# Ordering of the scratch tiles in ScalarE's sum-of-squares pass over the output rows (`rows_square`) of a hybrid attention and pooling layer

A Trainium2 kernel in raw Bass, reviewed for correctness before it was run.

## The reference

~~~python
import math
import jax, jax.numpy as jnp
from jax import lax
import numpy as np
D_MODEL = 2048
BATCH = 1
SEQ = 512
DEPTH = 1
CHUNK = 64
D_MIX = D_MODEL
SB_HEADS = 8
SB_HEAD_DIM = 128
D_SB = SB_HEADS * SB_HEAD_DIM
POOL_WINDOWS = (2, 4, 8, 16)
POOL_GROUPS = len(POOL_WINDOWS)
D_POOL = D_MIX - D_SB
POOL_GROUP = D_POOL // POOL_GROUPS
D_IN = 4 * D_SB + 2 * D_POOL
Q_BLOCK = 128
EPS = 1e-6
kernel_name = "hybrid_stickbreak_pool_block"
def _rmsnorm(x, gain):
    x32 = x.astype(jnp.float32)
    y = x32 * lax.rsqrt(jnp.mean(x32 * x32, axis=-1, keepdims=True) + EPS)
    return (y * gain.astype(jnp.float32)).astype(x.dtype)
def _stick_breaking(q, k, v):
    b, h, s, dh = q.shape
    nb = s // Q_BLOCK
    scale = 1.0 / math.sqrt(dh)
    k_pos = jnp.arange(s, dtype=jnp.int32)
    q_blocks = q.reshape(b, h, nb, Q_BLOCK, dh).transpose(2, 0, 1, 3, 4)
    starts = jnp.arange(nb, dtype=jnp.int32) * Q_BLOCK
    def block(args):
        q_blk, start = args
        q_pos = start + jnp.arange(Q_BLOCK, dtype=jnp.int32)
        z = jnp.einsum('bhqd,bhkd->bhqk', q_blk, k,
                       preferred_element_type=jnp.float32) * scale
        mask = k_pos[None, :] < q_pos[:, None]
        log_keep = jnp.where(mask, jax.nn.log_sigmoid(-z), 0.0)
        log_after = lax.cumsum(log_keep, axis=3, reverse=True) - log_keep
        a = jnp.where(mask, jnp.exp(jax.nn.log_sigmoid(z) + log_after), 0.0)
        return jnp.einsum('bhqk,bhkd->bhqd', a.astype(v.dtype), v)
    out = lax.map(block, (q_blocks, starts))
    return out.transpose(1, 2, 0, 3, 4).reshape(b, h, s, dh)
def _multiscale_pool(u, w_pool, pool_scale):
    b, s, _ = u.shape
    u32 = u.astype(jnp.float32)
    c = jnp.cumsum(u32, axis=1)
    t = jnp.arange(s, dtype=jnp.int32)
    outs = []
    for g, w in enumerate(POOL_WINDOWS):
        sl = slice(g * POOL_GROUP, (g + 1) * POOL_GROUP)
        cg = c[:, :, sl]
        lag = jnp.pad(cg[:, :s - w], ((0, 0), (w, 0), (0, 0)))
        count = jnp.minimum(t + 1, w).astype(jnp.float32)[None, :, None]
        mixed = (cg - lag) / count - u32[:, :, sl]
        outs.append(jnp.einsum('bsc,cd->bsd', mixed, w_pool[g].astype(jnp.float32)))
    y = jnp.concatenate(outs, axis=-1) * pool_scale.astype(jnp.float32)
    return y.astype(u.dtype)
def setup_inputs(seed: int = 0) -> dict:
    key = jax.random.key(seed)
    ks = jax.random.split(key, 8)
    x = jax.random.normal(ks[0], (BATCH, SEQ, D_MODEL), jnp.float32)
    pre_norm_gain = 1.0 + 0.05 * jax.random.normal(ks[1], (DEPTH, D_MODEL), jnp.float32)
    w_in = jax.random.normal(ks[2], (DEPTH, D_MODEL, D_IN), jnp.float32) * D_MODEL ** -0.5
    w_pool = jax.random.normal(ks[3], (DEPTH, POOL_GROUPS, POOL_GROUP, POOL_GROUP), jnp.float32) * POOL_GROUP ** -0.5
    pool_scale = 1.0 + 0.1 * jax.random.normal(ks[4], (DEPTH, D_POOL), jnp.float32)
    w_out = jax.random.normal(ks[5], (DEPTH, D_MIX, D_MODEL), jnp.float32) * D_MIX ** -0.5
    post_norm_gain = 1.0 + 0.05 * jax.random.normal(ks[6], (DEPTH, D_MODEL), jnp.float32)
    return {"x": x, "pre_norm_gain": pre_norm_gain, "w_in": w_in, "w_pool": w_pool,
            "pool_scale": pool_scale, "w_out": w_out, "post_norm_gain": post_norm_gain}
def reference(x, pre_norm_gain, w_in, w_pool, pool_scale, w_out, post_norm_gain):
    b, s, _ = x.shape
    split_at = [D_SB, 2 * D_SB, 3 * D_SB, 4 * D_SB, 4 * D_SB + D_POOL]
    h = x
    for layer in range(DEPTH):
        hn = _rmsnorm(h, pre_norm_gain[layer])
        proj = jnp.einsum('bsd,de->bse', hn, w_in[layer])
        q, k, v, g_a, u_b, g_b = jnp.split(proj, split_at, axis=-1)
        def heads(t):
            return t.reshape(b, s, SB_HEADS, SB_HEAD_DIM).transpose(0, 2, 1, 3)
        y_a = _stick_breaking(heads(q), heads(k), heads(v))
        y_a = y_a.transpose(0, 2, 1, 3).reshape(b, s, D_SB) * jax.nn.silu(g_a)
        y_b = _multiscale_pool(u_b, w_pool[layer], pool_scale[layer]) * jax.nn.silu(g_b)
        mix = jnp.concatenate([y_a, y_b], axis=-1)
        out = jnp.einsum('bse,ed->bsd', mix, w_out[layer])
        h = h + _rmsnorm(out, post_norm_gain[layer])
    return h
_drawn_inputs = setup_inputs
def setup_inputs(seed=0):
    import zlib
    import numpy as np
    out = dict(_drawn_inputs(seed))
    spreads = {}
    factors = {}
    for name, (base, spread) in spreads.items():
        noise = np.random.default_rng([zlib.crc32(name.encode()), seed]).standard_normal(out[name].shape)
        drawn = base * np.exp(spread * noise) if base else spread * noise
        out[name] = __import__('jax').numpy.asarray(drawn.astype(out[name].dtype))
    for name, factor in factors.items():
        out[name] = (out[name] * factor).astype(out[name].dtype)
    return out
~~~

## The kernel before

This version failed with a data race:

~~~text
RaceCondition: Single-core race (core 0)
WRITE(gate_work) without proper synchronization with prior op WRITE(gate_work) which is Activation instruction #475, but this WRITE is only synchronized with Activation instructions through #470.
Prior Instruction I-1578 : ACT Activation wait:S[rows_done]>=1 out=[dt.float32@gate_work_set:[[512, 128], [1, 512]], dt.float32@out_ss_set:[[16, 128], [1, 1]]] in=[dt.float32@ps_set+2048:[[4096, 128], [1, 512]], 0, 1, 0] func=ActivationFunctionType.Square  update:S[rows_squared]++1
Current Instruction I-1582 : ACT Activation wait:S[rows_done]>=3 out=[dt.float32@gate_work_set:[[512, 128], [1, 512]], dt.float32@out_ss_set+8:[[16, 128], [1, 1]]] in=[dt.float32@ps_set+3072:[[4096, 128], [1, 512]], 0, 1, 0] func=ActivationFunctionType.Square  update:S[rows_squared]++1
~~~

Parts that the change does not touch are left out, as marked.

~~~python
from contextlib import ExitStack
import concourse.bass as bass
from concourse import mybir
F32 = mybir.dt.float32
F32R = mybir.dt.float32r
ACT = mybir.ActivationFunctionType
ALU = mybir.AluOpType
AX_X = mybir.AxisListType.X
P = 128
BANK = 512
SEQ = 512
D = 2048
KT = D // P
HEADS = 8
HD = 128
D_SB = HEADS * HD
GROUPS = 4
WINDOWS = (2, 4, 8, 16)
MAX_WINDOW = WINDOWS[-1]
TT = SEQ // P
CHUNK = 2048
KC = CHUNK // BANK
KK = KT // KC
PER_HEAD = 5
HEAD_CHUNKS = PER_HEAD * HEADS
OUT_CHUNKS = (D // BANK) * KK
SCALE = float(HD) ** -0.5
EPS = 1e-6
WIDTH = [SEQ - P * b for b in range(TT)]
START = [0, BANK, 2 * BANK, BANK + WIDTH[1]]
TRI_COLS = sum(WIDTH)
PRODUCTS = 7
A11, R1, S2, S4, S3, A12, A22 = range(PRODUCTS)
HALF = SEQ // 2
KH = KT // 2
OPERAND = KH * HALF
QUARTER = KH * P
UNITS = HEAD_CHUNKS // 2
UNIT_KINDS = PER_HEAD
LAST_UNIT = UNITS - 1
V_STEPS = KT
V_ORDER = [k + half for k in range(KH) for half in (0, KH)]
STEPS = V_STEPS + PRODUCTS * UNITS
RAW_SLOTS = 7
HI_SLOTS = 3
X_SLOTS = 4
ROLE = [[2, 6, 0, 4, 3, 5, 1]]
# ... lines 48 to 50 left out
OUT_KK = (0, 2, 3, 1)
MIX_ORDER = (0, 1, 2, 3, 8, 9, 10, 11, 12, 13, 4, 5, 6, 14, 15, 7)
OUT_HALVES = 2 * OUT_CHUNKS
ROW_HALVES = 2 * TT
OUT_SLOTS = 4
# ... lines 56 to 73 left out
TURN = slot_turns()
def hybrid_layer(nc, xT, x, pre_gain, w_v, w_heads, w_pool, pool_scale, w_out, post_gain, out):
    with ExitStack() as ctx:
        def sb(name, shape, dt=F32, scope=ctx):
            return scope.enter_context(nc.sbuf_tensor(name, shape, dt))
        def sem(name):
            return ctx.enter_context(nc.semaphore(name))
        rstd_dram = nc.dram_tensor("rstd_dram", (SEQ,), F32, kind="Internal").ap()
# ... lines 82 to 150 left out
        ps = ctx.enter_context(nc.psum_tensor("ps", [P, 8 * BANK], F32))
# ... lines 152 to 154 left out
        Y = 3
        ACC = 4
        POOL = 6
        V_BANK = ((ACC, ACC + 1, 2, 0), (1, Y, POOL, POOL + 1))
        def product_bank(g):
            a = (ACC + g % 2) * BANK
            return ps[:, a:a + HALF]
        def rows_bank(dc, s):
            return bank((ACC if dc % 2 == 0 else 0) + s)
        gain_loaded = sem("gain_loaded")
        scale_loaded = sem("scale_loaded")
# ... lines 166 to 234 left out
        o_chunk_done = sem("o_chunk_done")
        rows_done = sem("rows_done")
        rows_free = sem("rows_free")
        rows_squared = sem("rows_squared")
        out_summed = sem("out_summed")
        out_ms_ready = sem("out_ms_ready")
        out_rstd_ready = sem("out_rstd_ready")
        final_done = sem("final_done")
        POOL_CONSTS = 4
        FINAL_PIECES = 2
# ... lines 245 to 372 left out
        def _(act):
# ... lines 374 to 456 left out
                        a_hi_raw(q)
                        a_hi_sum(q, R1)
                    if part == 1:
                        a_hi_sum(q, S2)
                        a_hi_sum(q, S3)
                    if part == 2:
                        a_hi_sum(q, S4)
            act.wait_ge(rstd_ready, 1)
            v_drain(0, 0)
            v_drain(0, 1)
            def copy_out(u, p):
                act.wait_ge(step_done, step_of(u, p) + 1)
                src = product_bank(step_of(u, p))
                if p == 0:
                    if u % UNIT_KINDS in (2, 4):
                        act.wait_ge(v_ready, u // UNIT_KINDS * 2 + u % UNIT_KINDS // 2)
                    act.activation(p0_copy(u), src, ACT.Copy).then_inc(copied, 1)
                elif p == 1:
                    if u > 0:
                        act.wait_ge(combined, 3 * u)
                    act.activation(p1_neg[:, :], src, ACT.Copy, scale=-1.0).then_inc(copied, 1)
                elif p == 2:
                    act.activation(p2_neg[:, :], src, ACT.Copy, scale=-1.0).then_inc(copied, 1)
                else:
                    act.activation(unit_tiles(u)[0][:, HALF:SEQ], src, ACT.Copy).then_inc(copied, 1)
            def k_hi_of(h, u):
                act.wait_ge(combined, 3 * u + 2)
                act.activation(k_hi[:, :], k_raw[:, :], ACT.Copy).then_inc(qk_hi_done, 1)
            def q_hi_of(h, u):
                act.wait_ge(combined, 3 * u + 3)
                act.wait_ge(copied, 4 * u + 4)
                act.activation(q_hi[:, :], q_raw[:, :], ACT.Copy, scale=SCALE).then_inc(qk_hi_done, 1)
            def softplus_exp(h):
                act.wait_ge(scores_done, h + 1)
                act.activation(tri[:, :], scores, ACT.Abs).then_inc(z_abs, 1)
                act.wait_ge(z_abs, h + 1)
                act.activation(tri[:, :], tri[:, :], ACT.Exp, scale=-1.0).then_inc(z_exp, 1)
            def softplus_ln(h):
                act.wait_ge(z_exp, h + 1)
                act.activation(tri[:, :], tri[:, :], ACT.Ln, bias=1.0).then_inc(z_ln, 1)
            def softplus_hi_of(h):
                act.wait_ge(softplus_masked, 2 * h + 2)
                if h % 2 == 1:
                    act.wait_ge(pool_done, h + 1)
                act.activation(tri_hi[:, :], tri[:, :], ACT.Copy).then_inc(softplus_hi, 1)
            def weights_exp_of(h):
                act.wait_ge(logits_done, h + 1)
                act.activation(tri[:, :], scores, ACT.Exp).then_inc(weights_exp, 1)
            def weights_hi_of(h):
                act.wait_ge(weights_masked, 2 * h + 2)
                act.activation(tri_hi[:, :], tri[:, :], ACT.Copy).then_inc(weights_hi, 1)
            def v_hi_of(h):
                if h == 0:
                    act.wait_ge(v_drained, 2 * TT)
                else:
                    act.wait_ge(y_done, h)
                act.activation(v_hi[:, :], mix_tile(h), ACT.Copy).then_inc(v_hi_done, 1)
            def gate_softplus(h, which):
                n = 2 * h + which
                u = h // 2 * UNIT_KINDS + (2, 4)[h % 2]
                act.wait_ge(combined, 3 * u + 2 + which)
                if which:
                    act.wait_ge(copied, 4 * u + 4)
                if n:
                    act.wait_ge(gate_done, n)
                src = mix_tile(h if which else HEADS + h)
                act.activation(gate_work[:, :], src, ACT.Abs).then_inc(gate_abs, 1)
                act.wait_ge(gate_abs, n + 1)
                act.activation(gate_work[:, :], gate_work[:, :], ACT.Exp, scale=-1.0).then_inc(gate_exp, 1)
                act.wait_ge(gate_exp, n + 1)
                act.activation(gate_work[:, :], gate_work[:, :], ACT.Ln, bias=1.0).then_inc(gate_ln, 1)
            def gate_sigmoid(h, which):
                n = 2 * h + which
                act.wait_ge(gate_logsig, n + 1)
                act.activation(gate_work[:, :], gate_work[:, :], ACT.Exp).then_inc(gate_sig, 1)
            def mixed_hi_of(z):
                act.wait_ge(u_mixed, z + 1)
                act.activation(mixed_hi[:, :], work[:, :], ACT.Copy).then_inc(mixed_hi_done, 1)
            def wp_hi_of(z):
                act.wait_ge(wp_loaded, 16 * (z + 1))
                act.activation(wp_hi[:, :], wp_raw[:, :], ACT.Copy).then_inc(wp_hi_done, 1)
            def mix_hi_of(k):
                act.wait_ge(step_done, step_of(LAST_UNIT, k // 4) + 1)
                if k < HEADS:
                    act.wait_ge(y_free, k + 1)
                else:
                    act.wait_ge(pool_free, k - HEADS + 1)
                act.activation(a_hi[:, k * SEQ:(k + 1) * SEQ], mix_tile(k), ACT.Copy).then_inc(mix_hi_done, 1)
            def o_hi_of(n):
                if n < OUT_SLOTS - 1:
                    act.wait_ge(step_done, step_of(LAST_UNIT, 4 + n) + 1)
                elif n == OUT_SLOTS - 1:
                    act.wait_ge(y_done, HEADS)
                else:
                    act.wait_ge(o_chunk_done, n - OUT_SLOTS + 1)
                for b in range(2):
                    j = 2 * n + b
                    act.wait_ge(raw_loaded[half_slot(j)], TURN["half", j])
                    act.activation(out_weights(a_hi, o_hi3, n % OUT_SLOTS)[:, b * QUARTER:(b + 1) * QUARTER],
                                   raw_slot(raw, half_slot(j)), ACT.Copy).then_inc(o_hi_done, 1)
            for u in range(UNITS):
                i, r = u // UNIT_KINDS, u % UNIT_KINDS
                h0, h1 = 2 * i, 2 * i + 1
                last = u == LAST_UNIT
                for p in range(PRODUCTS):
                    if p in (1, 2, 3):
                        copy_out(u, p - 1)
                    if p == 0 and u > 0:
                        copy_out(u - 1, 6)
                    if step_of(u, p) + 2 < STEPS:
                        w_hi_of(step_of(u, p) + 2)
                    if u == 0 and p < 3:
                        for s in ((2, 3), (0, 1), (2, 3))[p]:
                            v_drain(int(p > 0), s)
                    if r == 0:
                        if i > 0:
                            if p == 1:
                                gate_sigmoid(h0 - 1, 0)
                                weights_exp_of(h0 - 1)
                            if p == 2:
                                weights_hi_of(h0 - 1)
                            if p == 3:
                                gate_softplus(h0 - 1, 1)
                            if p == 5:
                                gate_sigmoid(h0 - 1, 1)
                        if p == 4:
                            v_hi_of(h0)
                        if p == 6:
                            k_hi_of(h0, u)
                    if r == 1:
                        if p == 0:
                            q_hi_of(h0, u - 1)
                        if p == 2:
                            softplus_exp(h0)
                        if p == 3:
                            softplus_ln(h0)
                        if p == 5:
                            softplus_hi_of(h0)
                    if r == 2:
                        if p == 1:
                            weights_exp_of(h0)
                        if p == 2:
                            weights_hi_of(h0)
                        if p == 3:
                            mixed_hi_of(2 * i)
                        if p == 5:
                            v_hi_of(h1)
                        if p == 6:
                            gate_softplus(h0, 0)
                    if r == 3:
                        if p == 1:
                            gate_sigmoid(h0, 0)
                            wp_hi_of(2 * i)
                        if p == 3:
                            gate_softplus(h0, 1)
                        if p == 5:
                            gate_sigmoid(h0, 1)
                            mixed_hi_of(2 * i + 1)
                        if p == 6:
                            k_hi_of(h1, u)
                    if r == 4:
                        if p == 0:
                            q_hi_of(h1, u - 1)
                        if p == 2:
                            softplus_exp(h1)
                        if p == 3:
                            softplus_ln(h1)
                            wp_hi_of(2 * i + 1)
                        if p == 5:
                            softplus_hi_of(h1)
                        if p == 6:
                            gate_softplus(h1, 0)
                    if last:
                        if p == 1:
                            mix_hi_of(0)
                        if p == 4:
                            for k in (1, 2, 3):
                                mix_hi_of(k)
                        if p == 5:
                            o_hi_of(0)
                        if p == 6:
                            o_hi_of(1)
                            for k in (8, 9):
                                mix_hi_of(k)
            h = HEADS - 1
            copy_out(LAST_UNIT, 6)
            gate_sigmoid(h, 0)
            mix_hi_of(10)
            mix_hi_of(11)
            weights_exp_of(h)
            gate_softplus(h, 1)
            weights_hi_of(h)
            gate_sigmoid(h, 1)
            for k in (12, 13, 4, 5, 6):
                mix_hi_of(k)
            o_hi_of(2)
            for k in (14, 15, 7):
                mix_hi_of(k)
            o_hi_of(3)
            def rows_square(s, dc):
                act.wait_ge(rows_done, TT * dc + s + 1)
                act.activation((work if s % 2 else gate_work)[:, :], rows_bank(dc, s), ACT.Square,
                               accum_out=out_ss[:, 4 * s + dc:4 * s + dc + 1]).then_inc(rows_squared, 1)
            for n in range(2, OUT_CHUNKS - KK):
                if n + 2 < OUT_CHUNKS - 1 and n > 1:
                    if n + 2 >= OUT_SLOTS:
                        o_hi_of(n + 2)
                if n == OUT_CHUNKS - KK - 1:
                    o_hi_of(OUT_CHUNKS - 2)
                if n % KK == KK - 1:
                    for s in range(TT):
                        rows_square(s, n // KK)
            o_hi_of(OUT_CHUNKS - 1)
            for s in range(TT):
                rows_square(s, TT - 1)
        @block.vector
        def _(dve):
            dve.memset(neg_half[:, :], -0.5).then_inc(vec_const, 1)
            dve.memset(ones_col[:, :], 1.0).then_inc(vec_const, 1)
            VEC = 2
            def x_lo_of(i):
                k = V_ORDER[i]
                dve.wait_ge(x_hi_done, i + 1)
                dve.scalar_tensor_tensor(x_lo[i % X_SLOTS][:, :], mix_tile(k), pre_gain_col[:, k:k + 1],
                                         x_hi[i % X_SLOTS][:, :].bitcast(F32),
                                         ALU.mult, ALU.subtract).then_inc(x_split, 1)
            def w_lo_of(g):
                dve.wait_ge(w_hi_done, g + 1)
                slot = step_slot(g)
                dve.tensor_tensor(raw_slot(raw_lo, slot), raw_slot(raw, slot), hi_slot(g).bitcast(F32),
                                  ALU.subtract).then_inc(w_split, 1)
            def w_sum(u, p):
                def landed(at):
                    dve.wait_ge(raw_loaded[ROLE[u][at]], TURN[u, at])
                if p == 1:
                    dve.wait_ge(step_done, step_of(u - 1, 4) + 1 if u else 14)
                    landed(0)
                    landed(4)
                    a, b, count = 0, 4, 1
                elif p == 2:
                    dve.wait_ge(step_done, step_of(u - 1, 5) + 1 if u else 15)
                    landed(3)
                    dve.wait_ge(w_summed, 4 * u + 1)
                    a, b = 1, 3
                elif p == 6:
                    dve.wait_ge(step_done, step_of(u - 1, 6) + 1 if u else 16)
                    landed(5)
                    dve.wait_ge(w_summed, 4 * u + 2)
                    a, b = 2, 5
                else:
                    a, b = 4, 3
                dve.tensor_tensor(raw_slot(raw, ROLE[u][p]), raw_slot(raw, ROLE[u][a]),
                                  raw_slot(raw, ROLE[u][b]), ALU.add).then_inc(w_summed, 1)
            def pairs(t, q, half, tok):
                k = half * KH + 2 * q
                return t[:, k * SEQ:(k + 2) * SEQ].rearrange(
                    "p (k t) -> p k t", k=2)[:, :, tok * HALF:(tok + 1) * HALF]
            def operand(t, op, q):
                a = op * OPERAND + 2 * q * HALF
                return t[:, a:a + 2 * HALF]
            def split3(t):
                return t.rearrange("p (k t) -> p k t", k=2)
            def hn_of(q):
                if q == 0:
                    dve.wait_ge(rstd_spread, 16)
                for k in (2 * q, 2 * q + 1, KH + 2 * q, KH + 2 * q + 1):
                    dve.scalar_tensor_tensor(mix_tile(k), mix_tile(k), pre_gain_col[:, k:k + 1],
                                             rstd_rows[:, :], ALU.mult, ALU.mult).then_inc(hn_done, 1)
                dve.wait_ge(hn_done, 4 * (q + 1))
                dve.tensor_tensor(split3(sum1[:, :]), pairs(mix, q, 1, 1), pairs(mix, q, 0, 1),
                                  ALU.subtract).then_inc(a_summed, 1)
            def a_lo_raw(q):
                dve.wait_ge(a_summed, 4 * q + 1)
                dve.scalar_tensor_tensor(split3(sum2[:, :]), split3(sum1[:, :]), -1.0,
                                         pairs(mix, q, 0, 0), ALU.mult,
                                         ALU.subtract).then_inc(a_summed, 1)
                a21 = pairs(mix, q, 0, 1)
                dve.tensor_tensor(a21, pairs(mix, q, 0, 0), a21, ALU.subtract).then_inc(a_summed, 1)
                for n, (op, half, tok) in enumerate(((A11, 0, 0), (A12, 1, 0), (A22, 1, 1))):
                    dve.wait_ge(a_hi_done, PRODUCTS * q + n + 1)
                    dve.tensor_tensor(split3(operand(a_lo, op, q)), pairs(mix, q, half, tok),
                                      split3(operand(a_hi, op, q)).bitcast(F32),
                                      ALU.subtract).then_inc(a_split, 1)
            def a_lo_sums(q):
                dve.wait_ge(a_hi_done, PRODUCTS * q + 4)
                dve.tensor_tensor(operand(a_lo, R1, q), sum1[:, :], operand(a_hi, R1, q).bitcast(F32),
                                  ALU.subtract).then_inc(a_split, 1)
                a12 = pairs(mix, q, 1, 0)
                dve.wait_ge(a_summed, 4 * q + 2)
                dve.scalar_tensor_tensor(a12, a12, -1.0, split3(sum2[:, :]), ALU.mult,
                                         ALU.subtract).then_inc(a_summed, 1)
                dve.wait_ge(a_hi_done, PRODUCTS * q + 5)
                dve.tensor_tensor(operand(a_lo, S2, q), sum2[:, :], operand(a_hi, S2, q).bitcast(F32),
                                  ALU.subtract).then_inc(a_split, 1)
                for n, (op, half, tok) in enumerate(((S3, 0, 1), (S4, 1, 0))):
                    dve.wait_ge(a_hi_done, PRODUCTS * q + 6 + n)
                    dve.tensor_tensor(split3(operand(a_lo, op, q)), pairs(mix, q, half, tok),
                                      split3(operand(a_hi, op, q)).bitcast(F32),
                                      ALU.subtract).then_inc(a_split, 1)
            dve.wait_ge(gain_loaded, 16)
            x_lo_of(0)
            dve.wait_ge(w0_hi_done, 1)
            dve.tensor_tensor(raw_lo[:, 0:BANK], raw[:, 0:BANK], w_hi[:, 0:BANK].bitcast(F32),
                              ALU.subtract).then_inc(w0_split, 1)
            dve.wait_ge(w_hi_done, 1)
            dve.tensor_tensor(raw_lo[:, BANK:2 * BANK], raw[:, BANK:2 * BANK],
                              w_hi[:, BANK:2 * BANK].bitcast(F32), ALU.subtract).then_inc(w_split, 1)
            x_lo_of(1)
            w_lo_of(1)
            x_lo_of(2)
            for i in range(V_STEPS):
                if i + 3 < V_STEPS:
                    x_lo_of(i + 3)
                if i >= V_STEPS - 2:
                    w_sum(0, i - V_STEPS + 3)
                w_lo_of(i + 2)
                if i == 0:
                    dve.wait_ge(pool_const, 1)
                    dve.reciprocal(positions[:, :], positions[:, :]).then_inc(vec_const, 1)
                    dve.wait_ge(vec_const, VEC + 1)
                    for g, w in enumerate(WINDOWS):
                        dve.tensor_scalar(count_fix[:, g * MAX_WINDOW:(g + 1) * MAX_WINDOW],
                                          positions[:, :], float(w), 1.0, ALU.mult,
                                          ALU.max).then_inc(vec_const, 1)
                if i == 3:
                    dve.wait_ge(squared, TT)
                    dve.tensor_scalar(ms_col[:, :], ss_col[:, :], 1.0 / D, EPS, ALU.mult,
                                      ALU.add).then_inc(ms_ready, 1)
                q, part = (i - 4) // 3, (i - 4) % 3
                if i >= 4:
                    if part == 0:
                        hn_of(q)
                    if part == 1:
                        a_lo_raw(q)
                    if part == 2:
                        a_lo_sums(q)
            def combine(u, p):
                n1, n2 = unit_tiles(u)
                dve.wait_ge(step_done, step_of(u, p) + 1)
                src = product_bank(step_of(u, p))
                if p == 3:
                    dve.wait_ge(copied, 4 * u + 3)
                    if u % UNIT_KINDS == 0 and u:
                        dve.wait_ge(y_done, u // UNIT_KINDS * 2)
                    if u % UNIT_KINDS in (2, 4):
                        dve.wait_ge(u_mixed, u // UNIT_KINDS * 2 + u % UNIT_KINDS // 2)
                    dve.tensor_tensor(n2[:, 0:HALF], p2_neg[:, :], src, ALU.subtract).then_inc(combined, 1)
                elif p == 4:
                    dve.tensor_tensor(n2[:, HALF:SEQ], p1_neg[:, :], src,
                                      ALU.subtract).then_inc(combined, 1)
                else:
                    dve.tensor_tensor(n1[:, 0:HALF], p0_copy(u), src, ALU.add).then_inc(combined, 1)
            def k_lo_of(h):
                dve.wait_ge(qk_hi_done, 2 * h + 1)
                dve.tensor_tensor(k_lo[:, :], k_raw[:, :], k_hi[:, :].bitcast(F32),
                                  ALU.subtract).then_inc(qk_ready, 1)
            def q_lo_of(h):
                dve.wait_ge(qk_hi_done, 2 * h + 2)
                dve.scalar_tensor_tensor(q_lo[:, :], q_raw[:, :], SCALE, q_hi[:, :].bitcast(F32),
                                         ALU.mult, ALU.subtract).then_inc(qk_ready, 1)
            def softplus_of(h):
                dve.wait_ge(z_ln, h + 1)
                dve.scalar_tensor_tensor(tri[:, :], scores, 0.0, tri[:, :],
                                         ALU.max, ALU.add).then_inc(softplus_done, 1)
            def softplus_lo_of(h):
                dve.wait_ge(softplus_hi, h + 1)
                dve.tensor_tensor(tri_lo[:, :], tri[:, :], tri_hi[:, :].bitcast(F32),
                                  ALU.subtract).then_inc(softplus_ready, 1)
            def weights_lo_of(h):
                dve.wait_ge(weights_hi, h + 1)
                dve.tensor_tensor(tri_lo[:, :], tri[:, :], tri_hi[:, :].bitcast(F32),
                                  ALU.subtract).then_inc(weights_ready, 1)
            def v_lo_of(h):
                dve.wait_ge(v_hi_done, h + 1)
                dve.tensor_tensor(v_lo[:, :], mix_tile(h), v_hi[:, :].bitcast(F32),
                                  ALU.subtract).then_inc(v_ready, 1)
            def y_of(h):
                dve.wait_ge(y_done, h + 1)
                dve.wait_ge(gate_done, 2 * h + 2)
                dve.tensor_tensor(mix_tile(h), bank(Y), mix_tile(h), ALU.mult).then_inc(y_free, 1)
            def gate_logsig_of(h, which):
                dve.wait_ge(gate_ln, 2 * h + which + 1)
                src = mix_tile(h if which else HEADS + h)
                dve.scalar_tensor_tensor(gate_work[:, :], src, 0.0, gate_work[:, :],
                                         ALU.min, ALU.subtract).then_inc(gate_logsig, 1)
            def gate_of(h, which):
                dve.wait_ge(gate_sig, 2 * h + which + 1)
                tile = mix_tile(h if which else HEADS + h)
                dve.tensor_tensor(tile, tile, gate_work[:, :], ALU.mult).then_inc(gate_done, 1)
            def u_window_of(z):
                u = z // 2 * UNIT_KINDS + 1
                src = mix_tile(HEADS + z)
                dve.wait_ge(copied, 4 * u + 4)
                dve.wait_ge(combined, 3 * u + 3)
                if z:
                    dve.wait_ge(pool_done, z)
                else:
                    dve.wait_ge(vec_const, VEC + 2 + GROUPS)
                dve.tensor_tensor_scan(cumsum[:, MAX_WINDOW:], ones_col[:, 0:1].to_broadcast([P, SEQ]),
                                       src, 0.0, ALU.mult, ALU.add).then_inc(u_summed, 1)
                lagged = MAX_WINDOW - WINDOWS[z // 2]
# ... lines 858 to 1005 left out
            o_lo_of(3)
            def rows_gain(s, dc):
                a = s * D + dc * BANK
                dve.tensor_tensor(mix[:, a:a + BANK], rows_bank(dc, s),
                                  post_gain_rows[:, dc * BANK:(dc + 1) * BANK],
                                  ALU.mult).then_inc(rows_free, 1)
            dve.wait_ge(rows_gain_loaded, 16)
            for n in range(2, OUT_CHUNKS - KK):
# ... lines 1014 to 1017 left out
                if n % KK == KK - 1:
                    for s in range(TT):
                        dve.wait_ge(rows_squared, TT * (n // KK) + s + 1)
                        rows_gain(s, n // KK)
            o_lo_of(OUT_CHUNKS - 1)
            for s in range(TT):
# ... lines 1024 to 1028 left out
                dve.wait_ge(out_summed, 2 * s + 2)
                dve.wait_ge(rows_squared, 12 + s + 1)
                dve.tensor_scalar(out_ms[:, s:s + 1], out_ss[:, 4 * s + 3:4 * s + 4],
                                  out_ms[:, s:s + 1], 1.0 / D, ALU.add,
# ... lines 1033 to 1076 left out
        def _(pe):
# ... lines 1078 to 1207 left out
            acts = (a_hi, a_lo)
            def rows_tile(dc, s, c):
                slot = (KK * dc + c) % OUT_SLOTS
                hi = out_weights(a_hi, o_hi3, slot)
                lo = out_weights(a_lo, o_lo3, slot)
                for k in range(KC):
                    a = (OUT_KK[c] * KC + k) * SEQ + s * P
                    mm = three(rows_bank(dc, s), both(acts, a, a + P),
                               both((hi, lo), k * BANK, (k + 1) * BANK),
                               c == 0 and k == 0, c == KK - 1 and k == KC - 1)
# ... lines 1218 to 1237 left out
            for n in range(2, OUT_CHUNKS - KK):
                dc, c = n // KK, n % KK
                pe.wait_ge(o_split, 2 * (n + 1))
                if dc == 0:
                    mix_needed(c)
                for s in range(TT):
                    if c == 0 and dc == 1 and s == Y:
                        pe.wait_ge(y_free, HEADS)
                    if c == 0 and dc == 2:
                        pe.wait_ge(rows_free, s + 1)
                    mm = rows_tile(dc, s, c)
                    if c == KK - 1 and s < TT - 1:
                        mm.then_inc(rows_done, 1)
                mm.then_inc(o_chunk_done, 1)
            for s in range(TT):
                pe.wait_ge(rows_free, TT + s + 1)
                for c in range(KK):
                    if s == 0:
                        pe.wait_ge(o_split, 2 * (OUT_CHUNKS - KK + c + 1))
                    mm = rows_tile(3, s, c)
                mm.then_inc(rows_done, 1)
def kernel(x, pre_norm_gain, w_in, w_pool, pool_scale, w_out, post_norm_gain):
    import numpy as np
# ... lines 1261 to 1284 left out
    args = {name: nc.dram_tensor(name, a.shape, F32, kind="ExternalInput").ap()
            for name, a in arrays.items()}
    out = nc.dram_tensor("out", (TT, P, D), F32, kind="ExternalOutput").ap()
# ... lines 1288 to 1291 left out
~~~

## The change

The output projection leaves its rows in PSUM, and ScalarE squares each block of 512 columns, using `accum_out` to collect the sums for the post-norm. The squared values themselves are thrown away into two scratch tiles, `gate_work` and `work`, taken in turn. The change numbers the squares `n = TT * dc + s` and, from the third on, makes each wait until square `n - 2`, the last to write the same scratch tile, has completed. This removes the reported write-after-write race while two squares can still be in flight.

~~~diff
--- before.py
+++ after.py
@@ -653,9 +653,12 @@
             for k in (14, 15, 7):
                 mix_hi_of(k)
             o_hi_of(3)
             def rows_square(s, dc):
-                act.wait_ge(rows_done, TT * dc + s + 1)
+                n = TT * dc + s
+                act.wait_ge(rows_done, n + 1)
+                if n >= 2:
+                    act.wait_ge(rows_squared, n - 1)
                 act.activation((work if s % 2 else gate_work)[:, :], rows_bank(dc, s), ACT.Square,
                                accum_out=out_ss[:, 4 * s + dc:4 * s + dc + 1]).then_inc(rows_squared, 1)
             for n in range(2, OUT_CHUNKS - KK):
                 if n + 2 < OUT_CHUNKS - 1 and n > 1:
~~~

## The check

The check is the build for the chip, then a run in the instruction-level simulator with its race detector on. The run must end, and the outputs must be finite and agree with the reference within bounds. The ways it can end:

A. it passes
B. a data race: two accesses to the same memory (SBUF, PSUM or DRAM) that nothing orders, a PSUM bank conflict among them
C. a semaphore race: a wait that different increments can meet, or an increment or clear that is not ordered with a wait and can change what the wait sees
D. deadlock or hang: instructions wait on each other for ever, whether the build finds the cycle, the simulator stops, or the run times out
E. NaN or inf turns up in an output or on the way
F. wrong values: finite, but they differ from the reference by more than the check allows
G. a read of memory that was never written or still holds another tile's data, or an access out of bounds
H. the build refuses the kernel: no space, an operand or instruction that the hardware rules do not allow, or a check of the builder such as low-precision accumulation
I. the chip stops the program with an error

## The review, before the run

**Constants.** `KT` = 16 and `KC` = 4, so `KK` = 4, `OUT_CHUNKS` = 16 and `TT` = 4. The main tail loop runs n = 2..11. `n % KK == KK - 1` holds at n = 3, 7 and 11, giving dc = 0, 1, 2. dc = 3 follows the loop.

**The new wait.** ScalarE calls `rows_square` in the order n = 0..15. `s % 2` equals n % 2, so n and n - 2 share a scratch tile. Only `rows_square` increments `rows_squared`, once per call. `act.wait_ge(rows_squared, n - 1)` therefore means squares 0..n-2 are complete. At n = 2 it asks for 1, which is square 0, the prior write in the report. The increments it needs come from earlier instructions on the same engine, so this wait cannot block by itself. The reported race is closed.

**First use of the scratch tiles.** Squares 0 and 1 overwrite what the gate and pool work left. The earlier run passed both before it stopped at square 2. This looks safe.

**`out_ss`.** Column `4 * s + dc` differs for all sixteen calls. Safe.

**PSUM banks.** Even dc uses banks 4..7 and odd dc uses 0..3. PE refills at dc = 2 after `rows_free >= s + 1` and at dc = 3 after `rows_free >= TT + s + 1`. `rows_gain` runs only after `rows_squared`, so ScalarE and VectorE do not read one bank together. At dc = 1, bank 3 is protected by `pe.wait_ge(y_free, HEADS)`. Safe.

**`mix` as destination of `rows_gain`.** PE needs all mix tiles split before chunk 3 ends. The chain through `rows_done` and `rows_squared` then orders VectorE's overwrite. Safe as far as the shown code reaches.

**`rows_done`, increments against waits.** This place deserves the least trust. ScalarE waits for `n + 1`, so for 1..16. PE increments in the main loop only under `if c == KK - 1 and s < TT - 1:`. That is s = 0, 1, 2 and never s = 3. The last row's matmul carries `mm.then_inc(o_chunk_done, 1)` instead.

- dc = 0, 1, 2 give 3 each, 9 in all.
- The last loop gives one per s, 4 more.
- The total is 13, against a largest wait of 16.

The trouble comes well before the end:

1. After chunk 3, `rows_done` is 3. `rows_square(3, 0)` waits for 4.
2. The next increment is chunk 7, s = 0, on PE.
3. Chunk 6 on PE needs `pe.wait_ge(o_split, 2 * (n + 1))` = 14, which requires the high parts of chunks 0..6.
4. ScalarE issues `o_hi_of(n + 2)`: chunk 4 at n = 2 and chunk 5 at n = 3. `o_hi_of(6)` comes at n = 4, behind the blocked `rows_square(3, 0)`.
5. PE can finish chunks 4 and 5, then stops at chunk 6. VectorE stops at `rows_squared >= 4` for `rows_gain(3, 0)`.

ScalarE waits for PE, PE waits for a split that starts on ScalarE, and VectorE waits for ScalarE. The earlier run could not show this. Its race fired at the square that waits for `rows_done>=3`, one call before the impossible wait.

Only an increment in omitted lines, such as PE lines 1218 to 1237, could rescue it. Those lie before this loop, apart from the end of `rows_tile` and `mix_needed`. An extra increment before the loop would release each square of dc = 0 one row early. An increment inside `rows_tile` for the last row is possible, but the `s < TT - 1` guard suggests that the last matmul's single update is already spent on `o_chunk_done`.

**Other races before the stall.** The new ground is square 2, `rows_gain(2, 0)` and PE chunks 4 and 5. The waits on `y_free`, `o_chunk_done` and `rows_squared`, among others, cover them.

**Numerics, shapes, legality.** The change adds only a wait. The build passed before, and nothing here alters operands.

Chances: A 4%, B 5%, C 1%, D 87%, E 0.5%, F 1%, G 0.5%, H 0.5%, I 0.5%.

Forecast: D

## The result

The version deadlocked.

~~~text
DeadlockException: Deadlock detected!
simulate(): machine quiescent with 56 timeline(s) still parked — deadlock:
  core 0 I-1585: parked on SemWait { wait: SyncWait { sync_type: semaphore, id: 197, ant_name: Some("rows_done"), wait_mode: sem_ge_imm, wait_value: Some(4), wait_reg: None }, receive_overhead_ns: 4 }
  core 0 I-2931: parked on SemWait { wait: SyncWait { sync_type: semaphore, id: 199, ant_name: Some("rows_squared"), wait_mode: sem_ge_imm, wait_value: Some(4), wait_reg: None }, receive_overhead_ns: 7 }
  core 0 I-2933: parked on DeviceAcquire { device: Engine { engine: DVE, component: WAIT_STAGE }, role: OTHER, parts: DeviceParts { mask: 65535, mode: 0 } }
  core 0 I-2935: parked on DeviceAcquire { device: Engine { engine: DVE, component: WAIT_STAGE }, role: OTHER, parts: DeviceParts { mask: 65535, mode: 0 } }
  core 0 I-2937: parked on DeviceAcquire { device: Engine { engine: DVE, component: WAIT_STAGE }, role: OTHER, parts: DeviceParts { mask: 65535, mode: 0 } }
  core 0 I-2939: parked on DeviceAcquire { device: Engine { engine: DVE, component: WAIT_STAGE }, role: OTHER, parts: DeviceParts { mask: 65535, mode: 0 } }
  core 0 I-2941: parked on DeviceAcquire { device: Engine { engine: DVE, component: WAIT_STAGE }, role: OTHER, parts: DeviceParts { mask: 65535, mode: 0 } }
  core 0 I-2943: parked on DeviceAcquire { device: Engine { engine: DVE, component: WAIT_STAGE }, role: OTHER, parts: DeviceParts { mask: 65535, mode: 0 } }
  core 0 I-2945: parked on DeviceAcquire { device: Engine { engine: DVE, component: WAIT_STAGE }, role: OTHER, parts: DeviceParts { mask: 65535, mode: 0 } }
  core 0 I-2947: parked on DeviceAcquire { device: Engine { engine: DVE, component: WAIT_STAGE }, role: OTHER, parts: DeviceParts { mask: 65535, mode: 0 } }
  core 0 I-2955: parked on DeviceAcquire { device: Engine { engine: DVE, component: ISSUE_QUEUE }, role: OTHER, parts: DeviceParts { mask: 65535, mode: 0 } }
  core 0 I-3107: parked on SemWait { wait: SyncWait { sync_type: semaphore, id: 201, ant_name: Some("out_ms_ready"), wait_mode: sem_ge_imm, wait_value: Some(1), wait_reg: None }, receive_overhead_ns: 35 }
  core 0 I-3109: parked on DeviceAcquire { device: Engine { engine: Pool, component: WAIT_STAGE }, role: OTHER, parts: DeviceParts { mask: 65535, mode: 0 } }
  core 0 I-3111: parked on DeviceAcquire { device: Engine { engine: Pool, component: WAIT_STAGE }, role: OTHER, parts: DeviceParts { mask: 65535, mode: 0 } }
  core 0 I-3113: parked on DeviceAcquire { device: Engine { engine: Pool, co
~~~

## The repair

A later version passed the same check. Against the failing version:

~~~diff
--- before.py
+++ after.py
@@ -649,19 +649,24 @@
             gate_sigmoid(h, 1)
             for k in (12, 13, 4, 5, 6):
                 mix_hi_of(k)
             o_hi_of(2)
             for k in (14, 15, 7):
                 mix_hi_of(k)
             o_hi_of(3)
             def rows_square(s, dc):
                 n = TT * dc + s
-                act.wait_ge(rows_done, n + 1)
+                if dc == 3:
+                    act.wait_ge(rows_done, 3 * 3 + s + 1)
+                elif s == TT - 1:
+                    act.wait_ge(o_chunk_done, KK * (dc + 1))
+                else:
+                    act.wait_ge(rows_done, 3 * dc + s + 1)
                 if n >= 2:
                     act.wait_ge(rows_squared, n - 1)
                 act.activation((work if s % 2 else gate_work)[:, :], rows_bank(dc, s), ACT.Square,
                                accum_out=out_ss[:, 4 * s + dc:4 * s + dc + 1]).then_inc(rows_squared, 1)
             for n in range(2, OUT_CHUNKS - KK):
                 if n + 2 < OUT_CHUNKS - 1 and n > 1:
                     if n + 2 >= OUT_SLOTS:
                         o_hi_of(n + 2)
                 if n == OUT_CHUNKS - KK - 1:
~~~

## Why

**Fault.** ScalarE waits as if `rows_done` rose once per row of every column block: `act.wait_ge(rows_done, n + 1)` with `n = TT * dc + s`, so its targets run from 1 to 16. In PE's main loop the increment stands under `if c == KK - 1 and s < TT - 1:`. With `TT` = 4, that gives three increments per block. The last row's final matmul carries `mm.then_inc(o_chunk_done, 1)` instead. Blocks 0, 1 and 2 give 9 and the closing loop gives 4, so the total is 13.

The change did not introduce this. The old line asked for `TT * dc + s + 1`, which is the same number. The earlier run was stopped by the race at the square waiting for `rows_done>=3`, one call before the first bad target. Ordering the scratch tiles let the simulator reach it.

**Order of events.**

1. On ScalarE, trip n = 3 of the tail loop issues `o_hi_of(5)` and then four squares with dc = 0. The first three have targets 1, 2 and 3, which chunk 3 supplies. The fourth, `rows_square(3, 0)`, wants 4. This matches I-1585, parked on `rows_done` with wait value 4.
2. The next increment in PE's code is at chunk 7, row 0. Before it, PE must pass `pe.wait_ge(o_split, 2 * (n + 1))`, which is 14 at chunk 6 and 16 at chunk 7.
3. On ScalarE, `o_hi_of(6)` belongs to trip n = 4 and `o_hi_of(7)` to trip n = 5. Both come after the parked square.
4. VectorE, in its own trip n = 3, waits at `dve.wait_ge(rows_squared, TT * (n // KK) + s + 1)` with s = 3, which is 4. This fits I-2931. The value alone does not name the engine, since the new ScalarE wait also asks for 4 at n = 5, but ScalarE is in order and has not reached that square. The DVE entries that follow I-2931 fit too.

So ScalarE waits for PE's chunk 7, PE needs splits of weights that ScalarE has yet to round, and VectorE waits for the square. The wait on `out_ms_ready`, which the entries after it suggest is Pool's, appears to lie downstream; the line that raises it is left out.

**Repair.** Three branches replace the one wait.

- `3 * dc + s + 1` matches the increments for rows 0 to 2 of blocks 0 to 2.
- For row 3, `act.wait_ge(o_chunk_done, KK * (dc + 1))` waits for 4, 8 or 12. That increment rides on the very matmul that finishes the row.
- For dc = 3, `3 * 3 + s + 1` gives 10 to 13, matching the closing loop, which increments for all four rows.

Each square now waits for the event that completes its own bank, so this is a cure. It does not merely silence the check. The line `act.wait_ge(rows_squared, n - 1)` is unchanged. It settles the earlier race and plays no part in the deadlock: at n = 3 it asks for 2, while the tool shows the fourth square parked on `rows_done`.

**Not settled.** The printed part of the list shows no PE entry, so PE's parking place is deduced. The body of `o_lo_of`, and the PE lines that handle chunks 0 and 1, are left out. That omitted lines also raise `o_chunk_done`, presumably for chunks 0 and 1, follows from the repaired version passing: the visible loop alone gives 10, short of the 12 that row 3 of block 2 waits for.

## On a chip

It would hang a chip as well: the fourth square's wait can never be met, so the run would end in a timeout. This rests on the semaphore counts in the code and on the Trainium skill ("Debugging Trainium Hangs"), which lists unsatisfiable semaphore waits as a cause of kernel hangs; no chip run is shown.

## The review in hindsight

The forecast was right, and the deciding step was comparing PE's guard with ScalarE's targets: "The total is 13, against a largest wait of 16." The review then placed the stall at the first bad target, `rows_square(3, 0)` waiting for 4, and named VectorE's stop at `rows_squared >= 4`. Both appear in the tool's message.

It also went beyond the edited wait. It closed the new `rows_squared` wait as unable to block by itself, then checked the neighbouring wait, whose expression the change had only rewritten, with the same value. Its reason why the earlier run had not shown the fault also holds, since that run stopped one call sooner.

The PE side, "PE can finish chunks 4 and 5, then stops at chunk 6", fits the shown code, but the printed message does not confirm it. The remark that the last matmul's single update is "already spent" is likewise not settled by any run, and the review marks it only as a suggestion. The review used it to discount an increment hidden in `rows_tile`; the wait found parked at 4 agrees that there was none for that row.

## What to carry to other kernels

When a race fix lets a kernel run further, recount every semaphore on the path that becomes reachable, including waits the change only rewrites: the earlier failure may have stopped just short of a second fault. Sum the increments over all loop trips with their guards and compare the total with the largest wait. Where a guard skips the last item because its instruction signals another semaphore, the consumer of that item must wait on that other semaphore, or on something ordered after the item.
